# A change to a kernel

A Trainium2 kernel in raw Bass. Each change is traced through the code before it is run; then its result is given, and at the end why.

## The inputs

From the reference program:

~~~python
D_MODEL = 1024
BATCH = 1
SEQ = 512
DEPTH = 1
POOL_WIDTH = D_MODEL // 2
POOL_WINDOWS = (2, 4, 8, 16)
N_POOL_GROUPS = len(POOL_WINDOWS)
POOL_GROUP = POOL_WIDTH // N_POOL_GROUPS
N_HEADS = 8
HEAD_DIM = 64
ATTN_WIDTH = N_HEADS * HEAD_DIM
MOBA_BLOCK = 256
MOBA_TOPK = 3
Q_CHUNK = 32
D_FF = 4 * D_MODEL
N_BRANCHES = 2
IN_WIDTH = POOL_WIDTH + 3 * ATTN_WIDTH + N_BRANCHES * D_MODEL
EPS = 1e-6
NEG = -1e30
DEPTH_2 = 2
N_MIXERS = 2
N_DIFF_LAYERS = (DEPTH_2 + 1) // 2
N_SWA_LAYERS = DEPTH_2 // 2
DIFF_HEADS = 8
DIFF_HEAD_DIM = D_MODEL // DIFF_HEADS // 2
DIFF_Q_BLOCK = 128
SWA_Q_HEADS = 16
SWA_KV_HEADS = 4
SWA_GROUP = SWA_Q_HEADS // SWA_KV_HEADS
SWA_HEAD_DIM = D_MODEL // SWA_Q_HEADS
WINDOW = 128
SWA_BLOCK = WINDOW
ROPE_DIM = 64
ROPE_THETA = 10000.0
D_FF_2 = 2816
CONV_WIDTH = 3
PLE_DIM = 256
_drawn_inputs = setup_inputs
def setup_inputs(seed=0):
    out = dict(first_inputs(seed))
    for name, value in second_inputs(seed + 1).items():
        if name != "x":
            out[name + "_2"] = value
    return out
def setup_inputs(seed=0):
    import zlib
    import numpy as np
    out = dict(_drawn_inputs(seed))
    spreads = {}
    factors = {'norm_mix_pre': 3.202,
     'b_gate': 25.634,
     'pool_scale': 11.615,
     'norm_mix_post': 11.205,
     'norm_mlp_pre': 17.527,
     'norm_mlp_post': 13.638,
     'ple_norm_2': 52.101,
     'diff_lambda_2': 5.525,
     'diff_subln_2': 9.155,
     'swa_sinks_2': 29.904,
     'ffn_conv_b_2': 14.106,
     'attn_norm_2': 2.691,
     'ffn_norm_2': 5.331}
    for name, (base, spread) in spreads.items():
        noise = np.random.default_rng([zlib.crc32(name.encode()), seed]).standard_normal(out[name].shape)
        drawn = base * np.exp(spread * noise) if base else spread * noise
        out[name] = __import__('jax').numpy.asarray(drawn.astype(out[name].dtype))
    for name, factor in factors.items():
        out[name] = (out[name] * factor).astype(out[name].dtype)
    return out
~~~

## The kernel

This version passes the check below. Parts that the changes do not touch are left out, as marked.

~~~python
from contextlib import ExitStack
import numpy as np
import concourse.bass as bass
from concourse import mybir
F = mybir.dt.float32
R = mybir.dt.float32r
I32 = mybir.dt.int32
ACT = mybir.ActivationFunctionType
ALU = mybir.AluOpType
AX = mybir.AxisListType.X
S = 512
NC = 8
EPS = 1e-6
BIG = 3.0e38
NU = 6
LOOK = 4
NP = 3
# ... lines 18 to 36 left out
    def mark(self, key, by=1):
        self.n += by
        self.at[key] = self.n
        return self.sem, by
class Lane:
    def __init__(self, e):
        self.e, self.seen = e, {}
    def wait_ge(self, signal, key):
        value = 0 if isinstance(self.e, Count) else signal.at[key]
        if self.seen.get(signal.name, 0) < value:
            self.seen[signal.name] = value
            self.e.wait_ge(signal.sem, value)
class Count:
    def wait_ge(self, *a, **k):
        return self
# ... lines 52 to 54 left out
class Pool:
    def __init__(self, views):
        self.views, self.free = dict(enumerate(views)), [(i, ()) for i in range(len(views))]
    def get(self):
        assert self.free, "no buffer is free"
        i, events = self.free.pop(0)
        return i, self.views[i], tuple(events)
# ... lines 62 to 68 left out
    def take_back(self, first):
        gone = [x for x in self.free if x[0] >= first]
        self.free = [x for x in self.free if x[0] < first]
        assert len(gone) == len(self.views) - first
        for i, _ in gone:
            del self.views[i]
        return tuple(t for _, ts in gone for t in ts)
def program(nc, A, out):
    with ExitStack() as ctx:
        m = Machine(nc, ctx)
        units = Schedule(m, A, out, None).units
        table = Schedule(m, A, out, units).rows
# ... lines 81 to 92 left out
class Machine:
    def __init__(self, nc, ctx):
        def sb(name, shape, dt):
            return ctx.enter_context(nc.sbuf_tensor(name, shape, dt))
        self.ra = sb("ra", [128, 32, 2, S], R)
        self.h = sb("h", [128, NC, S], F)
        self.raw = sb("raw", [128, NP, 2, S], F)
        self.fa = sb("fa", [128, 8, S], F)
        self.tmp = sb("tmp", [128, NT, S], F)
        self.ssq = sb("ssq", [128, S], F)
        self.rb = sb("rb", [128, S], F)
        self.mask = sb("mask", [128, 642], F)
        self.rope = sb("rope", [128, 2, S], F)
        self.ident = sb("ident", [128, 128], F)
        self.ones = sb("ones", [128, 2], F)
        self.vec = sb("vec", [128, NV], F)
        self.sm = sb("sm", [128, 96], F)
        self.smi = sb("smi", [128, 4], I32)
        self.gbuf = sb("gbuf", [128, 4, S], F)
        self.cr = sb("cr", [128, S], F)[:, :]
        self.sr = sb("sr", [128, S], F)[:, :]
        self.banks = [ctx.enter_context(nc.psum_tensor(f"b{i}", [128, S], F)) for i in range(8)]
        self.parked = nc.dram_tensor("parked", (2, 128, NC, S), F, kind="Internal").ap()
# ... lines 116 to 119 left out
    def sig(self, name):
        return self.signals.setdefault(name, Signal(name))
    def hl(self, i):
        return self.ra[:, i, 0, :], self.ra[:, i, 1, :]
    def vc(self, name, i):
        return self.vec[:, V_COLS[name] + i:V_COLS[name] + i + 1]
STB = 7
# ... lines 127 to 133 left out
C2 = piece(TWO_PI - C1)
C3 = float(np.float32(TWO_PI - C1 - C2))
def sync_program(e, m, table):
    w = Lane(e)
    for n, (kind, a) in enumerate(table):
        if kind == "load":
            landed, dst, src, before = a
            for t in before:
# ... lines 142 to 151 stand in the diff
            e.dma_start(dst, src).then_inc(*parked.mark(n, 16))
        elif kind == "store":
            dst, src, scaled, stored = a
            w.wait_ge(*scaled)
            e.dma_start(dst, src).then_inc(*stored.mark(n, 16))
        elif kind == "stored":
            w.wait_ge(*a)
def gpsimd_program(e, m, table):
    w = Lane(e)
    w_high, w_low, low, els = (m.sig(k) for k in ("w_high", "w_low_p", "low_p", "elem_p"))
    for n, (kind, a) in enumerate(table):
        if kind == "constants":
            e.memset(m.ident[:, :], 0.0).then_inc(*els.mark((n, 0)))
            e.memset(m.ones[:, :], 1.0).then_inc(*els.mark((n, 1)))
# ... lines 166 to 173 stand in the diff
        elif kind == "rest" and a[4] == "p":
            dl, dh, src, rounded = a[:4]
            w.wait_ge(*rounded)
            e.tensor_tensor(dl, src, dh.bitcast(F), ALU.subtract).then_inc(*low.mark(n))
        elif kind == "sum_square" and a[3] == "p":
            q, squared, sum_ready = a[:3]
            w.wait_ge(*squared)
            w.wait_ge(*sum_ready)
            e.tensor_tensor(m.ssq[:, :], m.ssq[:, :], q, ALU.add).then_inc(*els.mark(n))
        elif kind == "rope" and a[6] == "p":
            sh, t1, sr = a[0], a[1], a[5]
            w.wait_ge(m.sig("rope_v"), (n, 0))
            w.wait_ge(*a[9])
            e.tensor_tensor(sh, sh, sr, ALU.mult).then_inc(*els.mark((n, 0)))
            w.wait_ge(m.sig("rope_v"), (n, 1))
            w.wait_ge(els, (n, 0))
            e.tensor_tensor(t1, t1, sh, ALU.add).then_inc(*els.mark(n))
        elif kind == "silu":
            z, y, conv = a
            w.wait_ge(m.sig("act"), n)
            e.tensor_tensor(y, y, z, ALU.mult).then_inc(*els.mark(n))
        elif kind == "normalize" and a[2] == "p":
            p, su, _, inverse = a
            w.wait_ge(*inverse)
            e.tensor_scalar(p, p, su, 1.0, ALU.mult, ALU.mult).then_inc(*els.mark(n))
def scalar_program(e, m, table):
    w = Lane(e)
    w_high, high, square, act, soft = (m.sig(k) for k in ("w_high", "high", "square", "act", "soft_a"))
    for n, (kind, a) in enumerate(table):
        if kind == "hold" and a[0] == "act":
            for t in a[1]:
                w.wait_ge(*t)
        elif kind == "warm":
# ... lines 207 to 213 stand in the diff
            e.activation(wh, src, ACT.Copy).then_inc(*w_high.mark(n))
        elif kind == "round":
            dst, src, made, free, scale = a
            for t in made + free:
                w.wait_ge(*t)
            if scale != 1.0:
                e.activation(src, src, ACT.Copy, scale=scale).then_inc(*high.mark((n, 0)))
                w.wait_ge(high, (n, 0))
# ... lines 222 to 238 left out
        elif kind == "copy_rb":
# ... lines 240 to 243 left out
            e.activation(m.rb[:, :], m.banks[STB][:, :], ACT.Copy).then_inc(*act.mark(n))
# ... lines 245 to 269 left out
        elif kind == "sigmoid":
            z, bias, made = a
            w.wait_ge(*made)
            if bias is None:
# ... lines 274 to 286 left out
        elif kind == "lambda":
            z, landed = a
            w.wait_ge(m.sig("stat_v"), (n, 1))
# ... lines 290 to 306 left out
def tensor_program(e, m, table):
    w = Lane(e)
    mm, score, turned, pv, stat = (m.sig(k) for k in ("mm", "score", "turned", "pv", "stat_t"))
    for n, (kind, a) in enumerate(table):
        if kind == "mm":
            (wh, wl), split_done, (xh, xl), x_ready, places, bank_free, start, stop = a
            for t in bank_free:
                w.wait_ge(*t)
            if split_done is not None:
# ... lines 316 to 318 left out
            for j, (b, c) in enumerate(places):
                ps = m.banks[b][:, :]
                e.matmul(ps, wh[:, c:c + 128], xh, start=start, stop=False)
                e.matmul(ps, wh[:, c:c + 128], xl, start=False, stop=False)
                last = e.matmul(ps, wl[:, c:c + 128], xh, start=False, stop=stop)
                if stop or j == len(places) - 1:
                    last.then_inc(*mm.mark((n, j)))
        elif kind == "hold" and a[0] == "pe":
            for t in a[1]:
                w.wait_ge(*t)
        elif kind == "score":
# ... lines 330 to 333 left out
            rr, qs, ks = slice(row, row + 64), slice(128 * i, 128 * i + 128), slice(lo, lo + nk)
# ... lines 335 to 337 left out
        elif kind == "turn":
# ... lines 339 to 341 left out
            for q in range(blocks):
                x = e.transpose(m.banks[b][:, 128 * q:128 * q + 128], src[:, 128 * q:128 * q + 128], m.ident[:, :])
            x.then_inc(*turned.mark(n))
        elif kind == "pv":
# ... lines 346 to 348 left out
            first = True
            for k, (_, kt, lo, hi) in enumerate(parts):
                vs = slice(128 * kt, 128 * kt + 128)
                ph, pl = (pt[z][:, kt, lo:hi] for z in range(2))
                dst = m.banks[b][:, 256 * pr + lo:256 * pr + hi]
                e.matmul(dst, vh[:, vs], ph, start=first, stop=False, skip_group_check=True)
                e.matmul(dst, vh[:, vs], pl, start=False, stop=False, skip_group_check=True)
                x = e.matmul(dst, vl[:, vs], ph, start=False, stop=k == len(parts) - 1, skip_group_check=True)
                first = False
            x.then_inc(*pv.mark(n))
        elif kind == "pv_halves":
# ... lines 360 to 362 left out
            for k, (_, kt, lo, hi) in enumerate(parts):
# ... lines 364 to 367 left out
            x.then_inc(*pv.mark(n))
        elif kind == "columns":
            parts, free = a[0], a[1]
            for t in free:
                w.wait_ge(*t)
            for k, (src, made) in enumerate(parts):
                w.wait_ge(*made)
                for i in range(4):
                    x = e.matmul(m.banks[STB][:, i:i + 1], src[:, 128 * i:128 * i + 128], m.ones[:, 0:1],
# ... lines 377 to 382 stand in the diff
            for t in free:
                w.wait_ge(*t)
            for q in range(4):
                x = e.matmul(m.banks[STB][:, 128 * q:128 * q + 128],
                             m.sm[:, col + q:col + q + 1].to_broadcast([128, 128]), m.ident[:, :],
                             start=True, stop=True)
            x.then_inc(*stat.mark(n))
        elif kind == "pool_mm":
# ... lines 391 to 394 left out
            e.matmul(ps, pwh[:, cs], gh, start=True, stop=False)
            e.matmul(ps, pwh[:, cs], gl, start=False, stop=False)
            e.matmul(ps, pwl[:, cs], gh, start=False, stop=True).then_inc(*mm.mark((n, 0)))
def vector_program(e, m, table):
    w = Lane(e)
    evac, low, soft, els, stat, rope = (m.sig(k) for k in ("evac", "low_v", "soft_v", "elem_v", "stat_v", "rope_v"))
    banks = m.banks
    for n, (kind, a) in enumerate(table):
# ... lines 403 to 408 stand in the diff
            e.tensor_tensor(dl, src, dh.bitcast(F), ALU.subtract).then_inc(*low.mark(n))
        elif kind == "input_low":
            (uh, ul), src, g, rounded, made, free = a
            w.wait_ge(*rounded)
            for t in made + free:
                w.wait_ge(*t)
            e.scalar_tensor_tensor(out=ul, in0=src, scalar=g, in1=uh.bitcast(F), op0=ALU.mult,
                                   op1=ALU.subtract).then_inc(*low.mark(n))
# ... lines 417 to 421 left out
        elif kind == "columns":
            D, col, sm_free, eps = a[2], a[3], a[4], a[5]
            x, y, s = banks[STB][:, 16:20], m.sm[:, col:col + 4], banks[STB][:, 32:36]
            w.wait_ge(m.sig("stat_t"), n)
            for t in sm_free:
                w.wait_ge(*t)
            if eps is None:
                e.tensor_scalar(x, banks[STB][:, 0:4], 1.0 / D, EPS, ALU.mult, ALU.add).then_inc(*stat.mark((n, 0)))
            else:
                w.wait_ge(*eps[1])
                e.scalar_tensor_tensor(out=x, in0=banks[STB][:, 0:4], scalar=1.0 / D, in1=eps[0], op0=ALU.mult,
# ... lines 433 to 439 left out
            for _ in range(3):
# ... lines 441 to 450 left out
        elif kind == "angles":
# ... lines 452 to 462 left out
            elif step == 4:
                x = e.tensor_scalar(n1, n1, MAGIC, None, ALU.subtract)
            elif step == 5:
                x = e.tensor_scalar(nh, n1, 2.0 ** -12, MAGIC, ALU.mult, ALU.add)
            elif step == 6:
                x = e.tensor_scalar(nh, nh, MAGIC, None, ALU.subtract)
# ... lines 469 to 482 left out
        elif kind == "sine":
            dst, r, reduced, which = a
            if which:
                w.wait_ge(m.sig("act"), n)
# ... lines 487 to 518 left out
        elif kind == "normalize" and a[2] == "v":
            p, su, _, inverse = a
# ... lines 521 to 536 left out
        elif kind in ("turn_low", "out_low"):
            dl, dh, src, rounded = a
            w.wait_ge(*rounded)
            e.tensor_tensor(dl, src, dh.bitcast(F), ALU.subtract).then_inc(*low.mark(n))
# ... lines 541 to 570 left out
        elif kind == "double":
# ... lines 572 to 575 left out
            e.tensor_tensor(dst[:, width:S], src[:, width:S], src[:, 0:S - width], ALU.add).then_inc(*els.mark((n, 0)))
            e.tensor_copy(dst[:, 0:width], src[:, 0:width]).then_inc(*els.mark(n))
        elif kind == "mean":
# ... lines 579 to 581 left out
            e.tensor_tensor(dst[:, 0:16], src[:, 0:16], m.vec[:, c:c + 16], ALU.mult).then_inc(*els.mark((n, 0)))
            w.wait_ge(els, (n, 0))
            e.tensor_tensor(dst[:, 0:16], dst[:, 0:16], x[:, 0:16], ALU.subtract).then_inc(*els.mark((n, 1)))
            e.scalar_tensor_tensor(out=dst[:, 16:S], in0=src[:, 16:S], scalar=1.0 / (2 << g), in1=x[:, 16:S],
                                   op0=ALU.mult, op1=ALU.subtract).then_inc(*els.mark(n))
# ... lines 587 to 602 left out
        elif kind == "residual_norm":
# ... lines 604 to 609 left out
            e.tensor_tensor(ps, y, banks[STB][:, :], ALU.mult).then_inc(*els.mark((n, 0)))
# ... lines 611 to 626 left out
        elif kind == "lambda":
            z, landed = a
            w.wait_ge(*landed)
# ... lines 630 to 635 left out
            w.wait_ge(m.sig("act"), n)
            e.tensor_tensor(m.lam, z[:, 387:388], z[:, 386:387], ALU.subtract).then_inc(*stat.mark((n, 2)))
# ... lines 638 to 640 left out
            e.tensor_scalar(m.sink8, m.vec[:, s:s + 16], 8.0, None, ALU.mult).then_inc(*stat.mark((n, 4)))
# ... lines 642 to 656 left out
        elif kind == "out_scale":
# ... lines 658 to 660 left out
            e.scalar_tensor_tensor(out=z, in0=z, scalar=m.subg, in1=banks[STB][:, :], op0=ALU.mult,
                                   op1=ALU.mult).then_inc(*els.mark(n))
        elif kind == "conv_two":
            y, z, left, right, one, times = a
            w.wait_ge(*one)
            e.scalar_tensor_tensor(out=y[:, 1:S], in0=z[:, 0:S - 1], scalar=left, in1=y[:, 1:S], op0=ALU.mult,
                                   op1=ALU.add).then_inc(*els.mark((n, 0)))
            w.wait_ge(els, (n, 0))
            e.scalar_tensor_tensor(out=y[:, 0:S - 1], in0=z[:, 1:S], scalar=right, in1=y[:, 0:S - 1], op0=ALU.mult,
                                   op1=ALU.add).then_inc(*els.mark((n, 1)))
            if times is not None:
# ... lines 672 to 682 left out
        elif kind == "final":
# ... lines 684 to 687 left out
            e.tensor_tensor(m.h[:, k, :], m.h[:, k, :], banks[STB][:, :], ALU.mult).then_inc(*els.mark(n))
def piece_time(n):
    return 0.16 + 0.53 * n / S
PSUM_READS = ("scaled_out", "scaled_q", "relu", "gated", "accumulate", "residual", "out_copy", "out_scale", "final",
              "out_low", "pool_scale")
def duration(kind, engine, a):
    if engine == "pe":
# ... lines 695 to 700 left out
        if kind in ("pv", "pv_halves"):
            return sum((3 if kind == "pv" else 2) * (0.109 if hi - lo == 128 else 0.12) for _, _, lo, hi in a[3])
        return 0.9
    if engine == "gp":
        return 0.6 if kind == "normalize" else 2.6 if kind == "rope" else 1.35
    if kind in ("row_max", "mask_min", "exp", "normalize", "turn_high", "turn_low", "combine"):
        n = a[1] if kind == "row_max" else a[0].shape[1] * (a[0].shape[2] if len(a[0].shape) == 3 else 1)
        n = S if kind in ("row_max", "combine") else n
# ... lines 709 to 711 left out
    if kind in ("reciprocal", "sum_ratio", "sink_column", "eps_sums"):
# ... lines 713 to 715 left out
    if kind in ("rope", "residual_norm", "fold_rope", "lambda"):
        return 1.5
    if kind == "conv_two":
        return 3.0 if a[5] is None else 3.7
# ... lines 720 to 722 left out
class Schedule:
    def __init__(self, m, A, out, units):
        self.m, self.plan, self.units, self.rows = m, units, [], []
        self.last = {}
        self.clock = dict(pe=0.0, ve=0.0, ac=0.0, gp=0.0)
        self.begun, self.ended = [], {}
        build(self, m, A, out)
    def row(self, kind, *args):
        self.rows.append((kind, args))
        self.begun.append(self.time_of(args))
        return len(self.rows) - 1
# ... lines 734 to 742 left out
    def done(self, engine, name, key):
        n = key[0] if isinstance(key, tuple) else key
        kind, args = self.rows[n]
        start = max(self.clock[engine], self.begun[n] + 0.06)
        took = duration(kind, engine, args)
        self.begun[n] = self.ended[(name, key)] = start + took
        self.clock[engine] = start + max(0.06, took - (0.0 if engine in ("pe", "gp") else 0.09))
        self.last[engine] = (self.m.sig(name), key)
        return self.last[engine]
    def now(self, engine):
        return (self.last[engine],) if engine in self.last else ()
class Flow:
    def __init__(self, sc):
        self.sc, self.products, self.waiting = sc, None, []
    def add(self, process):
        step = next(process, None)
        if step is not None:
# ... lines 760 to 763 left out
    def run(self, products):
        self.products = products
        sc, more = self.sc, True
        while self.waiting or more:
            ripe = []
            for entry in self.waiting:
                events = entry[2]()
                if events is not None:
                    ripe.append((sc.time_of(tuple(events)), entry))
            now = sc.clock["pe"]
# ... lines 774 to 790 left out
            self.resume(min(ripe, key=lambda x: x[0])[1])
def build(sc, m, A, out):
    h, fa, sm, banks, vec, hl, vc = m.h, m.fa, m.sm, m.banks, m.vec, m.hl, m.vc
    row, done, now, plan = sc.row, sc.done, sc.now, sc.plan
    rope, cr, sr = m.rope, m.cr, m.sr
    U_A = [hl(i) for i in range(8)]
    U_B = [hl(24 + i) for i in range(8)]
    U = list(U_A)
    WS = [hl(8 + i) for i in range(NU)]
# ... lines 800 to 806 stand in the diff
    landed_of = {}
    def put_weights(k):
# ... lines 809 to 823 stand in the diff
        u = st["used"]
        st["used"] += 1
        if u % 2 == 0:
            sc.units.append((name, idx // 2))
        if plan is None:
            return u, WS[u % NU], None
        assert plan[u // 2] == (name, idx // 2), (plan[u // 2], name, idx)
        while st["split"] < min(total, u + 1 + min(LOOK, 1 + u)):
            put_split(st["split"])
            st["split"] += 1
        return u, WS[u % NU], unit_tok[u]
    flow = Flow(sc)
    launch = flow.add
# ... lines 837 to 840 left out
    def banks_of(lb, n):
        if None in [bank_free[b] for b in lb[:n]]:
            return None
        bs = [rot(lb) for _ in range(n)]
# ... lines 845 to 848 left out
    def multiply(unit, places, x, freed, start, stop, evac=None):
# ... lines 850 to 852 left out
        unit_used[u] = done("pe", "mm", (n, len(places) - 1))
        if stop:
            for j, (b, _) in enumerate(places):
                evac(j, b, (m.sig("mm"), (n, j)))
    def linear(name, G, K, rhs, ntiles, evac, lb, first=0):
        kk = 4 // G
        base = first * K // 4
        for g in range(ntiles // G):
            got = banks_of(lb, G)
            while got is None:
# ... lines 863 to 865 left out
            for ku in range(K // kk):
                unit = next_unit(name, base + g * (K // kk) + ku)
                for q in range(kk):
                    k = ku * kk + q
                    while rhs(k) is None:
                        yield "idle"
                    places = tuple((b, (q * G + j) * 128) for j, b in enumerate(bs))
                    multiply(unit, places, rhs(k), freed, k == 0, k == K - 1,
                             lambda j, b, t: evac(first + g * G + j, b, t))
                    freed = ()
                    yield
    def linear_pairs(name, rhs, ntiles, evac, lb):
        for j in range(ntiles):
# ... lines 879 to 881 left out
            while got is None:
# ... lines 883 to 885 left out
            for k in range(2):
                while rhs(k) is None:
                    yield "idle"
                multiply(unit, ((b, (2 * k + j % 2) * 128),), rhs(k), freed, k == 0, k == 1,
                         lambda _, b, t: evac(j, b, t))
# ... lines 891 to 894 left out
    def take_back(first):
        gone, n = [], len(T.views) - first
        while True:
            gone += [x for x in T.free if x[0] >= first]
            T.free = [x for x in T.free if x[0] < first]
# ... lines 900 to 902 left out
        for i, _ in gone:
            del T.views[i]
        return tuple(t for _, ts in gone for t in ts)
    def parts_of(dst, src, made, eng, free, tell, scale=1.0):
# ... lines 907 to 911 left out
        tell(done("ve", "low_v", n) if eng == "v" else done("gp", "low_p", n))
    stat = dict(sum_free=(), rb_use=(), cols={})
    def rstd_cols(parts, D, col, eps=None):
        n = row("columns", tuple(parts), bank_free[STB], D, col, stat["cols"].get(col, ()), eps)
        done("pe", "stat_t", n)
        bank_free[STB] = stat["cols"][col] = (done("ve", "stat_v", n),)
        return stat["cols"][col][0]
    def spread(col, rooted):
        n = row("spread", col, rooted, bank_free[STB])
        bank_free[STB] = None
        return done("pe", "stat_t", n)
    def norm(slots, sums=None, rank=-3, keep=False, two=False):
        return dict(slots=slots, tok=[None] * NC, n=0, sum=None, rb=None, spread=None, last=False, sums=sums, rank=rank, keep=keep, two=two)
    def rhs_of(x):
        return lambda k: (*x["slots"][k], x["tok"][k]) if x["tok"][k] else None
    def square(x, src, made, then=None):
        yield 0, "ac", lambda: (made,) if x["n"] == 0 or (x["sum"] and T.free) else None
        x["n"] += 1
        if x["n"] == 1:
            x["sum"] = done("ac", "square", row("square_first", src, (made,), stat["sum_free"]))
            x["left"] = NC - 1
# ... lines 933 to 935 left out
        i, q, free = T.get()
# ... lines 937 to 943 left out
        eng = "v" if x["left"] == 1 else x["sums"] or ("p" if sc.clock["gp"] + 0.5 < sc.clock["ve"] else "v")
        n = row("sum_square", q, s, x["sum"], eng)
        x["sum"] = done("ve", "elem_v", n) if eng == "v" else done("gp", "elem_p", n)
# ... lines 947 to 950 left out
    def root(x, more=None):
        made = (x["sum"], more[2]) if more else (x["sum"],)
        yield x["rank"], "pe", lambda: None if bank_free[STB] is None else (*made, *bank_free[STB])
# ... lines 954 to 957 left out
        yield -4 if x["rank"] == -2 else -3, "pe", lambda: None if bank_free[STB] is None else (v, *bank_free[STB])
# ... lines 959 to 966 left out
        bank_free[STB] = (x["rb"],)
    def scaled(x, b, tok, need=3):
        yield 0, "v", lambda: (tok, x["rb"]) if x["rb"] and len(T.free) >= need else None
        i, z, free = T.get()
        v = done("ve", "evac", row("scaled_out", z, b, x["rb"], free, tok))
        bank_free[b] = stat["rb_use"] = (v,)
        return i, z, v
    nin = [0]
    def load(dst, src, *before, after=None):
        sig = m.sig(f"in{nin[0]}")
        nin[0] += 1
# ... lines 978 to 997 stand in the diff
        yield 0, "ac", lambda: (*h_tok[k], *free)
        rounded = done("ac", "high", row("input_high", uh, h[:, k, :], g, h_tok[k], tuple(free)))
        yield 0, "v", lambda: (rounded,)
        n = row("input_low", (uh, ul), h[:, k, :], g, rounded, h_tok[k], tuple(free))
        x["tok"][k] = (done("ve", "low_v", n),)
    def input_of(x, k, gain, free):
        launch(make_u(x, k, (gain[0], gain[1] + k), free))
        launch(square(x, h[:, k, :], h_tok[k][0]))
    def input_in_bank(x, k, gain, free, b, made):
# ... lines 1007 to 1010 left out
        h_tok[k] = (done("ac", "act", row("copy_out", h[:, k, :], b, made, ())),)
        launch(square(x, h[:, k, :], h_tok[k][0]))
        yield 0, "v", lambda: h_tok[k]
        n = row("input_low", (uh, ul), ps, g, h_tok[k][0], (made,), free)
        x["tok"][k] = (done("ve", "low_v", n),)
        bank_free[b] = (x["tok"][k][0], h_tok[k][0])
    def residual_in_bank(b, j, made):
        return done("ve", "evac", row("residual", banks[b][:, :], banks[b][:, :], h[:, j, :], (made,), h_tok[j]))
    t_rope = []
    def rope_table(which, shift, add):
        yield 0, "v", lambda: () if len(T.free) > 6 else None
        (i0, ang, f0), (i1, n1, f1), (i2, nh, f2), (i3, r, f3) = (T.get() for _ in range(4))
        v = load(ang.bitcast(I32), A["pos"], *f0)
        before = (*f1, *f2, *f3)
# ... lines 1025 to 1041 left out
    def outputs(name, part, ready, scores_done, evac, early):
        def add(j, b, tok):
            h_tok[j] = bank_free[b] = (done("ve", "evac", row("residual", h[:, j, :], banks[b][:, :], h[:, j, :], (tok,),
                                                             h_tok[j])),)
# ... lines 1046 to 1059 left out
        yield from linear_pairs(name + "d", lambda k: part(6 + k) if ready(6 + k) else None, 8, evac,
                                [*LB7, STB])
    heads_used, scored = set(), set()
    def heads(n, VT, span, O, PTb, P_of, p_done, rank0, per):
# ... lines 1064 to 1078 left out
        def turns_of(t):
            for i in range(4):
                def need():
                    if (t, i) not in p_done or bank_free[tbk[0]] is None or (t and (t - 1, i // 2) not in used):
# ... lines 1083 to 1094 left out
        def products_of(t):
            for pr in range(2):
                def need():
                    if (t, 2 * pr) not in small or (t, 2 * pr + 1) not in small or VT(t) is None:
                        return None
                    if pr == 0 and bank_free[obk] is None:
# ... lines 1101 to 1125 left out
    def attention_pairs(npairs, Q, KT, VT, span, c0, sinks, mask_of, slope, O, PTb, norm_on):
# ... lines 1127 to 1130 left out
        def soft(t, i, b, score):
# ... lines 1132 to 1148 left out
            else:
                yield 0, "gp", lambda: (r,)
                p_done[(t, i)] = done("gp", "elem_p", row("normalize", p, su, norm_on, r))
        def scores(p):
            for i in range(4):
                def need():
                    if len(PB.free) < 2 or None in (bank_free[sbk[0]], bank_free[sbk[1]]):
                        return None
                    if Q(2 * p) is None or KT(2 * p) is None:
# ... lines 1158 to 1165 left out
                for t in (2 * p, 2 * p + 1):
                    k, buf, free = PB.get()
# ... lines 1168 to 1187 left out
    def attention_diff(n, Q, KT, VT, span, O, PTb):
# ... lines 1189 to 1192 left out
        def soft(t, i, bs, score):
# ... lines 1194 to 1197 left out
            for c, b in enumerate(bs):
                nm = sm[:, 24 + 4 * k + c:25 + 4 * k + c]
                v = done("ve", "soft_v", row("row_max", nm, b, score[c], ()))
                parts.append((b, (a, pb)[c], nm, su[c], v,
                              ((*x["free"], *sum1_free.get(t % 2, ())), x["pb_free"])[c]))
# ... lines 1203 to 1206 left out
            e = (m.sig("soft_a"), (r, 1))
            sum1_tok[t] = sum1_tok.get(t, ()) + (e,)
# ... lines 1209 to 1214 left out
        def scores(t):
            for i in range(4):
                def need():
                    if not PB.free or not T.free or None in (bank_free[sbk[0]], bank_free[sbk[1]]):
                        return None
                    if Q(t) is None or KT(t) is None:
# ... lines 1221 to 1224 left out
                k, a, free = PB.get()
                ti, pb, tfree = T.get()
                bs, score = [], []
                for c in range(2):
                    b = rot(sbk)
                    qh, ql, _, qt = Q(t)
                    kh, kl, _, kt_ = KT(t)
# ... lines 1232 to 1250 left out
    def v_tile(x, dst, key, gate, halves=True):
        def process(b, tok):
            i, z, v = yield from scaled(x, b, tok, 5)
            yield 0, "pe", lambda: (v, *bank_free[tbk[0]]) if gate() and bank_free[tbk[0]] is not None else None
# ... lines 1255 to 1266 left out
        return lambda _, b, tok: launch(process(b, tok))
# ... lines 1268 to 1272 left out
    def rope_tile(dst, key, scale=1.0, gate=always, free=lambda: now("pe"), eng="p", low="p"):
        def process(b, tok):
            yield 0, "v", lambda: (tok, t_cr[0]) if t_cr[0] and len(T.free) >= 5 else None
            i, sh, f1 = T.get()
            j, t1, f2 = T.get()
            n = row("rope", sh, t1, b, tok, cr, sr, eng, f1, f2, t_cr[0])
            bank_free[b] = (done("ve", "rope_v", (n, 1)),)
            g = done("ve", "rope_v", n) if eng == "v" else done("gp", "elem_p", n)
# ... lines 1281 to 1286 left out
        return lambda _, b, tok: launch(process(b, tok))
    o_tok = {}
    def parts_of_head(slot, t):
        return m.ra[:, slot, :, :].rearrange("p a b -> p (a b)")[:, 128 * (t % 2):]
    def halves_of(slot):
        x = m.ra[:, slot, :, :].rearrange("p a b -> p (a b)").rearrange("p (k z f) -> p z k f", z=2, f=64)
        return x[:, 0, :, :], x[:, 1, :, :]
    def O1(t, pv_done):
        j, r = t // 2, 64 * (t % 2)
        oh, ol = (z[r:r + 64, :] for z in hl(OO + j))
        src, other = banks[obk][r:r + 64, :], banks[obk][64 - r:128 - r, :]
# ... lines 1298 to 1308 left out
        o_tok[j] = o_tok.get(j, ()) + (lo,)
# ... lines 1310 to 1318 left out
    def small_consts():
        yield 0, "v", lambda: () if len(T.free) > 4 else None
        i, z, free = T.get()
        n = row("lambda", z, load(z[:, 0:256], A["lam"], *free))
# ... lines 1323 to 1325 left out
    def layer_input(l, k, free):
        yield 0, "ac", lambda: () if len(T.free) > 4 else None
        i, z, f = T.get()
        t_p = load(z, A["p"][l][:, k, :], *f)
# ... lines 1330 to 1333 left out
    def park(l):
        def f(j, b, tok):
            def process():
                yield 0, "ac", lambda: (tok,) if len(T.free) > 2 else None
                i, z, free = T.get()
                c = done("ac", "act", row("copy_out", z, b, tok, free))
                bank_free[b] = (c,)
                sig = m.sig(f"parked{l}{j}")
                n = row("park", m.parked[l][:, j, :], z, c, sig)
                sc.begun[n] += 3.0
                parked[(l, j)] = (sig, n)
                T.release(i, (sig, n))
            launch(process())
        return f
    def layer_projection(l, lb):
        rp = lambda k: (*hl(24 + k), pts[(l, k)]) if (l, k) in pts else None
        yield from linear_pairs(f"p_p{l}", rp, 8, park(l), lb)
    OO = X0 + 6
    def first_block():
# ... lines 1353 to 1364 stand in the diff
            def process(b, tok):
                gate = lambda: j < 2 or j - 2 in scored
                if gain is None:
                    i, z, v = yield from scaled(u, b, tok, 5)
                else:
                    yield 0, "v", lambda: (tok, u["rb"]) if u["rb"] and len(T.free) >= 5 else None
                    i, z, free = T.get()
                    v = done("ve", "evac", row("scaled_q", z, b, gain, u["rb"], free, tok))
                    bank_free[b] = stat["rb_use"] = (v,)
# ... lines 1374 to 1378 left out
            return lambda _, b, tok: launch(process(b, tok))
        def pool_in(g):
            def process(b, tok):
                i0, x, v = yield from scaled(u, b, tok, 5)
                yield 0, "v", lambda: (v,) if len(T.free) > 3 else None
                (i1, y1, f1), (i2, y2, f2) = T.get(), T.get()
# ... lines 1385 to 1396 left out
            return lambda _, b, tok: launch(process(b, tok))
# ... lines 1398 to 1412 left out
        for j in range(1, 4):
            gate = lambda j=j: j < 2 or 2 * j - 3 in heads_used
            for name, ev in (("w_q", qk_tile(j, 0, qs(j))), ("w_k", qk_tile(j, 1, None)),
                             ("w_v", v_tile(u, VV + j % 2, ("v", j), gate))):
                yield from linear(name, 1, 8, rhs_u, 1, ev, lb, first=j - 1)
# ... lines 1418 to 1422 left out
        def pool_weights():
            yield 0, "ac", lambda: () if len(T.free) > 2 and 7 in heads_used else None
            i, raw, free = T.get()
            t = load(raw, A["pool_w"], *free)
# ... lines 1427 to 1429 left out
            yield from parts_of(pw_parts, raw, (t,), "v", lambda: now("pe"), tell)
        pool_done = {}
        def pool_product(g):
            yield 0, "pe", lambda: (*pw_tok, *p_in[g], *bank_free[LB7[0]]) if (
                pw_tok and g in p_in and T.free and bank_free[LB7[0]] is not None) else None
            b = rot(LB7)
            n = row("pool_mm", pw_parts, slice(128 * g, 128 * g + 128), hl(PY + g), b, (*bank_free[b], *pw_tok, *p_in[g]))
            t = done("pe", "mm", (n, 0))
            bank_free[b] = None
            i, z, free = T.get()
# ... lines 1440 to 1480 left out
        rhs_o1 = lambda k: (*hl(OO + k), o_tok[k]) if len(o_tok.get(k, ())) == 2 else None
# ... lines 1482 to 1484 left out
        yield from linear("w_gp", 2, 8, rhs_u, 2, evac_g(0), LB2, first=0)
        yield from linear("w_ga", 2, 8, rhs_u, 2, evac_g(8), LB2, first=0)
# ... lines 1487 to 1489 left out
        for jj in range(4):
            if jj:
                yield from linear("w_gp", 2, 8, rhs_u, 2, evac_g(0), LB7, first=2 * jj)
                yield from linear("w_ga", 2, 8, rhs_u, 2, evac_g(8), LB7, first=2 * jj)
            if jj == 3:
                t_u_free = now("pe")
            yield from linear("w_bp", 2, 4, rhs_p, 2, evac_bp, LB7, first=2 * jj)
            yield from linear("w_ba", 2, 4, rhs_o1, 2, evac_ba, LB7, first=2 * jj)
        rhs_m = lambda k: (*hl(MM[k]), m_tok[k]) if k in m_tok else None
        def post_norm(gain, nxt, u_free, spare):
            yn = norm(None, rank=-2, keep=True, two=True)
            u = norm(U_A, rank=-2 if nxt[0] == "attn" else -3)
            def residual(k):
                yield 0, "v", lambda: (yn["rb"], y_tok[k], *bank_free[spare[0]]) if yn["rb"] and (
                    bank_free[spare[0]] is not None) and (k < 2 or u["tok"][k - 2]) else None
# ... lines 1505 to 1509 left out
                if k + 1 < NC:
                    launch(residual(k + 1))
                else:
                    bank_free[STB] = (v,)
# ... lines 1514 to 1531 left out
        def evac_up(blk):
            def f(j, b, tok):
                q = j - 4 * blk
                def process():
                    if blk == 0:
                        yield 0, "ac", lambda: (tok,) if len(T.free) > 1 else None
                        i, z, free = T.get()
# ... lines 1539 to 1543 left out
                    else:
                        yield 0, "v", lambda: (tok, u2["rb"]) if u2["rb"] and len(T.free) > 1 else None
                        i, z, free = T.get()
# ... lines 1547 to 1556 left out
        def evac_acc(first, last, yn):
            def f(j, b, tok):
                if first:
                    y_tok[j] = done("ac", "act", row("copy_out", y_chunk(j), b, tok, h_tok[j]))
# ... lines 1561 to 1569 left out
        for blk in range(NB + 1):
# ... lines 1571 to 1576 left out
            if blk < NB:
                yield from linear("w_up", 4, 8, rhs_u2, 4, evac_up(blk), LB7, first=4 * blk)
            if blk == NB:
                yn3, u3 = post_norm("mlp_post", ("attn", 0), now("pe"), [4, 5, 6])
            if blk >= 1:
                yield from linear("w_down", 1, 4, rhs_a(blk - 1), 8, lambda j, bk, t, b=blk: evac_acc(b == 1, b == NB, yn3)(
                    j - 8 * (b - 1), bk, t), LB7, first=8 * (blk - 1))
# ... lines 1584 to 1586 left out
    def residual_to(nxt, u, free):
        def f(j, b, tok):
            v = done("ve", "evac", row("residual", h[:, j, :], banks[b][:, :], h[:, j, :], (tok,), h_tok[j]))
            h_tok[j] = bank_free[b] = (v,)
# ... lines 1591 to 1596 left out
    def second_block_diff(u):
# ... lines 1598 to 1602 left out
        def O2(t, pv_done):
            yield 0, "ac", lambda: (pv_done,) if T.free else None
            i, z, f1 = T.get()
# ... lines 1606 to 1608 left out
            j, q, f2 = T.get()
# ... lines 1610 to 1613 left out
            yield -5, "pe", lambda: None if bank_free[STB] is None else (sq, *bank_free[STB])
            v = rstd_cols(((q, sq),), 128.0, 12, (sm[:, 64:68], eps))
            T.release(j, *now("pe"))
            yield -5, "pe", lambda: None if bank_free[STB] is None else (v, *bank_free[STB])
# ... lines 1618 to 1620 left out
            bank_free[STB] = (w,)
# ... lines 1622 to 1625 left out
        attention_diff(8,
# ... lines 1627 to 1629 left out
                       lambda i: (0, S), O2, PT2)
# ... lines 1631 to 1635 left out
        for t in range(1, 8):
# ... lines 1637 to 1639 left out
            for name, ev in (("d_q", rope_tile(base, ("q2", t), 0.125, gate)), ("d_k", rope_tile(base + 1, ("k2", t), 1.0, gate)),
                             ("d_v", v_tile(u, VV + t % 2, ("v2", t), vgate, False)))[1 if t == 1 else 0:]:
                yield from linear(name, 1, 8, rhs_u, 1, ev, lb, first=t - (2 if name == "d_q" else 1))
# ... lines 1643 to 1648 left out
    def ffn2(l, u, slots, nxt_gain):
# ... lines 1650 to 1652 left out
        T.lend([cr, sr], *now("ve"), *now("gp"))
        pl = {}
        def fetch():
            yield 0, "ac", lambda: heads_end
            for j in range(0, NC, 2):
                pl[j] = pl[j + 1] = load(fa[:, j:j + 2, :], m.parked[l][:, j:j + 2, :], *heads_end, parked[(l, j)],
# ... lines 1659 to 1699 left out
        def up(b):
            G, off = (4, 4 * b) if b < 5 else (2, 20)
            sfx, fst = ("", 4 * b) if b < 5 else ("t", 0)
            for val in (False, True):
                ev = evac_conv(b, val)
                yield from linear(f"f_{'gv'[val]}{l}{sfx}", G, 8, rhs_u, G, lambda j, bk, t: ev(j - fst + off, bk, t),
                                  LB7, first=fst)
# ... lines 1707 to 1829 left out
    def whole():
# ... lines 1831 to 1834 left out
        x, _ = yield from ffn2(1, u, None, None)
# ... lines 1836 to 1937 left out
~~~

## The check

Each version is built for the chip and then run in the instruction-level simulator with its race detector on. The run must end, and the outputs must be finite and agree with the reference within bounds. A version can fail by a data race, a semaphore race, a deadlock, NaN or inf, wrong values, a read of memory that it has not written, or a refusal by the build. The simulator fills memory that was never written with NaN and refuses most reads of bytes that still belong to an earlier tile.

## Change 1, to the kernel above

~~~diff
--- before.py
+++ after.py
@@ -142,10 +142,10 @@
                 w.wait_ge(*t)
             e.dma_start(dst, src).then_inc(*landed.mark(n, 16))
         elif kind == "weights":
-            slot, src, split_of_slot, landed = a
-            if split_of_slot is not None:
-                w.wait_ge(*split_of_slot)
-            e.dma_start(m.raw[:, slot, :, :].rearrange("p a b -> p (a b)"), src).then_inc(*landed.mark(n, 16))
+            slot, units, src, split_of_slot, landed = a
+            for t in split_of_slot:
+                w.wait_ge(*t)
+            e.dma_start(m.raw[:, slot, units, :].rearrange("p a b -> p (a b)"), src).then_inc(*landed.mark(n, 16))
         elif kind == "park":
             dst, src, copied, parked = a
             w.wait_ge(*copied)
@@ -166,8 +166,8 @@
             w.wait_ge(els, (n, 0))
             e.affine_select(out=m.ident[:, :], in_=m.ident[:, :], compare_op=ALU.not_equal, fill=1.0, base=0,
                             pattern=[[-1, 128]], channel_multiplier=1).then_inc(*els.mark(n))
-        elif kind == "split":
-            src, (wh, wl), landed, unit_used = a
+        elif kind == "split" and a[4] == "p":
+            src, (wh, wl), landed, unit_used, _ = a
             w.wait_ge(*landed)
             w.wait_ge(w_high, n)
             e.tensor_tensor(wl, src, wh.bitcast(F), ALU.subtract).then_inc(*w_low.mark(n))
@@ -207,7 +207,7 @@
             w.wait_ge(*a[0])
             e.activation(m.sm[:, 94:95], m.ones[:, 0:1], ACT.Copy).then_inc(*act.mark(n))
         elif kind == "split":
-            src, (wh, wl), landed, unit_used = a
+            src, (wh, wl), landed, unit_used, _ = a
             w.wait_ge(*landed)
             if unit_used is not None:
                 w.wait_ge(*unit_used)
@@ -377,6 +377,11 @@
                                  start=k == 0 and i == 0, stop=k == len(parts) - 1 and i == 3,
                                  skip_group_check=True)
             x.then_inc(*stat.mark(n))
+        elif kind == "busy":
+            b, count = a
+            for q in range(count):
+                x = e.matmul(m.banks[b][:, 0:128], m.ident[:, :], m.ident[:, :], start=True, stop=True)
+            x.then_inc(*stat.mark(n))
         elif kind == "spread":
             col, rooted, free = a
             w.wait_ge(*rooted)
@@ -403,6 +408,11 @@
         if kind == "hold" and a[0] == "dve":
             for t in a[1]:
                 w.wait_ge(*t)
+        elif kind == "split" and a[4] == "v":
+            src, (wh, wl), landed, unit_used, _ = a
+            w.wait_ge(*landed)
+            w.wait_ge(m.sig("w_high"), n)
+            e.tensor_tensor(wl, src, wh.bitcast(F), ALU.subtract).then_inc(*m.sig("w_low_v").mark(n))
         elif kind == "rest" and a[4] == "v":
             dl, dh, src, rounded = a[:4]
             w.wait_ge(*rounded)
@@ -800,7 +810,7 @@
     X0 = 8 + NU
     bank_free = [()] * 8
     st = dict(split=0, used=0)
-    slot_split = [None] * NP
+    slot_split = [()] * NP
     unit_tok = {}
     unit_used = {}
     total = len(plan) * 2 if plan else 0
@@ -809,15 +819,19 @@
         slot = k % NP
         name, i = plan[k]
         sig = m.sig(f"raw{slot}")
-        landed_of[k] = (sig, row("weights", slot, A[name][i], slot_split[slot], sig))
+        landed_of[2 * k] = landed_of[2 * k + 1] = (sig, row("weights", slot, slice(0, 2), A[name][i], slot_split[slot], sig))
+    def put_first_weights(z):
+        name, i = plan[0]
+        sig = m.sig(f"first{z}")
+        landed_of[z] = (sig, row("weights", 0, slice(z, z + 1), A[name][i][:, S * z:S * z + S], (), sig))
     def put_split(u):
         k = u // 2
         slot = k % NP
-        n = row("split", m.raw[:, slot, u % 2, :], WS[u % NU], landed_of[k], unit_used.get(u - NU))
+        n = row("split", m.raw[:, slot, u % 2, :], WS[u % NU], landed_of[u], unit_used.get(u - NU), "p" if u else "v")
         done("ac", "w_high", n)
-        unit_tok[u] = done("gp", "w_low_p", n)
+        unit_tok[u] = done("gp", "w_low_p", n) if u else done("ve", "w_low_v", n)
         if u % 2:
-            slot_split[slot] = unit_tok[u]
+            slot_split[slot] = (unit_tok[u - 1], unit_tok[u])
             if k + NP < len(plan):
                 put_weights(k + NP)
     def next_unit(name, idx):
@@ -978,20 +992,27 @@
         n = row("load", sig, dst, src, before)
         sc.begun[n] = max(sc.begun[n], sc.clock["pe"]) + 3.5 if after is None else after
         return (sig, n)
+    if plan:
+        put_first_weights(0)
     h_tok = [(load(h[:, 0, :], A["x"][:, 0, :], after=0.0),)]
-    t_vec = load(vec[:, :], A["vec"], after=0.0)
+    t_gain = load(vec[:, 0:NC], A["vec"][:, 0:NC], after=0.0)
     for i, (a, b) in enumerate(((1, 2), (2, 4), (4, 6), (6, 8))):
-        if plan and i < NP:
+        if plan and i == 0:
+            put_first_weights(1)
+        elif plan and i < NP:
             put_weights(i)
-        h_tok += [(load(h[:, a:b, :], A["x"][:, a:b, :], after=(1.0, 3.0, 6.0, 7.5)[i]),)] * (b - a)
+        h_tok += [(load(h[:, a:b, :], A["x"][:, a:b, :], after=(0.5, 3.0, 5.0, 6.5)[i]),)] * (b - a)
+    t_vec = load(vec[:, NC:], A["vec"][:, NC:], after=7.5)
     t_cst = load(m.mask[:, 0:S], A["alibi"])
     n = row("constants")
     row("warm", (m.sig("elem_p"), (n, 1)))
     t_id = done("gp", "elem_p", n)
     row("hold", "pe", (t_id,))
+    done("pe", "stat_t", row("busy", STB, 17))
+    sc.clock["pe"] = 0.0
     row("hold", "dve", (t_id,))
-    row("hold", "act", (t_vec,))
-    row("hold", "dve", (t_vec,))
+    row("hold", "act", (t_gain,))
+    row("hold", "dve", (t_gain,))
     def make_u(x, k, gain, free):
         uh, ul = x["slots"][k]
         g = vc(*gain)
@@ -1353,12 +1374,20 @@
         nonlocal OO
         QK, VV, OO, PY, PT1 = X0, X0 + 4, X0 + 6, X0 + 10, X0 + 14
         u = norm(U_A, "v", -2)
+        if plan:
+            put_split(0)
+            st["split"] = 1
         launch(make_u(u, 0, ("mix_pre", 0), ()))
         while u["tok"][0] is None:
             yield "idle"
         launch(square(u, h[:, 0, :], h_tok[0][0]))
         for k in range(1, NC):
             input_of(u, k, ("mix_pre", 0), ())
+        def vectors():
+            yield 0, "v", lambda: (t_vec,) if u["n"] == NC else None
+            row("hold", "dve", (t_vec,))
+            row("hold", "act", (t_vec,))
+        launch(vectors())
         rhs_u = rhs_of(u)
         p_in = {}
         def qk_tile(j, which, gain):
~~~

### Trace

1. Hunks in order.
- Sync "weights": the row gains `units`, and waits become a loop over tokens. Touches `m.raw[:, slot, units, :]`.
- GpSimd "split": only rows with `a[4] == "p"`.
- Scalar "split": unpacks five fields.
- Tensor "busy": `count` matmuls into `m.banks[b][:, 0:128]`, increments `stat_t`.
- Vector "split" for "v": writes `wl`, increments new `w_low_v`.
- `slot_split` starts as `()` per slot.
- `landed_of` is keyed by unit; `put_first_weights(z)` uses `first0`, `first1`. `put_split` chooses the engine.
- Startup: weight half 0 first, `vec` split at column NC=8, new load order, busy row on bank 7, holds on `t_gain`.
- `first_block`: `put_split(0)` early; process `vectors()` adds holds on `t_vec`.

2. Weights by hand. `put_first_weights(0)` writes raw[:,0,0:1,:], flattened to [128,512], from `A[name][i][:, 0:512]`; z=1 writes raw[:,0,1:2,:] from columns 512:1024. The full form flattened (a b) as 2x512, so the halves have the same meaning. The loop gives i=0 the second half, i=1 slot 1, i=2 slot 2, and i=3 nothing. All three slots are filled, each half on its own semaphore, so two DMAs in flight do not share a count.

3. Does unit u find its landing token? Units 0 and 1 use `first0` and `first1`. `put_weights(1)` sets keys 2 and 3, `put_weights(2)` keys 4 and 5, and k=3 keys 6 and 7. `put_split(u)` reads `landed_of[u]`. In the first pass `plan` is None and all these calls are skipped. A middle unit such as 7 has slot 0 and raw[:,0,1], which the k=3 transfer wrote. Keys agree.

4. Can k=3 overwrite raw slot 0 while unit 0 is still being read? Its readers are Scalar (high part) and now Vector (low part), while unit 1's low is on GpSimd. `slot_split[slot] = (unit_tok[u - 1], unit_tok[u])` holds `w_low_v` and `w_low_p`; sync waits for both. Each low wait follows `w_high` of the same row, so Scalar's reads are covered too. For later slots both tokens are GpSimd's. `raw0` now starts with k=3 and its count is taken from marks, so nothing expects the old first 16.

5. Split on Vector: `w.wait_ge(*landed)`, then wait on `w_high` at n, then `tensor_tensor(wl, src, wh.bitcast(F), subtract)`. Both inputs are SBUF at partition 0, the same form as the printed "rest" instruction; no quadrant mismatch arises. WS[0] is hl(8), apart from U_A at 0..7. The matmul receives `unit_tok[0]` as `split_done`; its wait lies in left-out lines 316-318, untouched and fed a token of the same form. Unit 6 reuses WS[0]: Scalar waits `unit_used[0]`, and GpSimd waits Scalar's `w_high`. No overwrite is exposed there.

6. Can one row be split twice or not at all? `put_split(0)` then `st["split"] = 1`; `next_unit` starts its loop at 1 for u=0, with limit min(total, 0+1+1)=2, so unit 1 follows. A row with "p" is skipped by Vector, one with "v" by GpSimd. Exactly one low writer exists per unit.

7. Deadlock at startup? The sync queue issues first0, x[0], gain, first1 and the rest with `before` empty. Scalar holds on `t_gain`, then waits first0, produces `w_high`; Vector waits gain, first0, `w_high`. Scalar's split needs nothing from Vector or PE. The chain ends at unconditional DMAs.

8. The busy row. Ident is fp32 [128,128] in SBUF, output 512 bytes per partition in bank 7, within one bank. `row("hold", "pe", (t_id,))` precedes it, and `t_id` is the mark on `affine_select`, so ident is complete. All 17 have start and stop true. Does any other engine touch bank 7 meanwhile? Vector's first printed access there is "columns", after `w.wait_ge(m.sig("stat_t"), n)` for a later PE row. The Trainium skill (PSUM) says matmul writes land in issue order, so that wait also covers the busy row.

9. Does busy leave bits that spoil the column sums? "columns" has `start=k == 0 and i == 0`; by the PSUM page that clears the whole bank over the written quadrants. Columns 1..3 then overwrite at k=0 and add afterwards. Stale values in columns 0..127 are not added. `stat_t` gains one increment with its own key, and counted keys shift together.

10. Scheduling side: `done` for busy sets `last["pe"]` to a valid token, then the PE clock returns to 0. These are estimates only; real waits come from tokens. Slices as row arguments already occur in "pool_mm". `time_of` and the rest of `duration` are left out.

11. Now `vec`. Columns 0..7 are ordered by `t_gain`; the rest arrive under `t_vec`. The first users are `vc("mix_pre", k)` for k=0..7. Are they columns 0..7? `V_COLS` is left out; the diff's `vec[:, 0:NC]` is consistent only with mix_pre at 0, which the page cannot confirm.

12. Who reads columns 8 onward before the new holds? `vectors()` is ripe when `u["n"] == NC`, at about t=7.5. `scaled_q` and pool "mean" need `u["rb"]`, which follows the complete sum, spread and copy. Gates come later still. At the eighth square the process becomes eligible, while sum, columns, reciprocal, spread and `copy_rb` are still to be scheduled. The resume rule in 774-790 is left out, yet the dependency distance favours `vectors()`.

13. A harder reader: "lambda" does `tensor_scalar(m.sink8, m.vec[:, s:s + 16], ...)` on Vector with a need of only `len(T.free) > 4`, and waits for its own load. If launched before `u["n"]` reaches 8, that read could come ahead of the holds on `t_vec`. Its launch site and that of the rope table are left out; they serve the second block, so a late launch is natural. This stays open.

14. Do both reading engines get the hold? `row("hold", "dve", (t_vec,))` and `row("hold", "act", (t_vec,))` are both emitted. No printed GpSimd or PE instruction reads `vec`. The two DMAs into `vec` write disjoint columns.

15. Weighing: raw buffers, splits, bank 7 and semaphores all close on printed lines. The riskiest new access is any read of `vec` past column 7, closed for the first block's printed users by the `u["n"] == NC` holds ahead of work needing `u["rb"]`. The remaining danger is a hidden early reader, which would show as a race with the second `vec` load. The forecast is a pass.

Verdict before the run: it passes the check (chance of passing: 80 in 100).

### Result

The version passed the check.

## Why change 1 passed

A near version failed with a data race:

~~~text
RaceCondition: Single-core race (core 0)
WRITE(raw) without proper synchronization with prior op READ(raw) which is DVE instruction #1, but this WRITE is only synchronized with DVE instructions through #0. The current op is SDMA packets on HWDGE queue of SP (qSPDynamicHW) engines 0,1,2,3,4,5,6,7,8,9,10,11,12,13,14,15 (#12 on engine 0).
Prior Instruction I-17197 : DVE TensorTensor wait:S[w_high]>=1 out=[dt.float32r@ra_set+8704:[[32768, 128], [1, 512]]] in=[dt.float32@raw_set:[[3072, 128], [1, 512]], dt.float32@ra_set+8192:[[32768, 128], [1, 512]]] op=AluOpType.subtract  update:S[w_low_v]++1
[cut]
~~~

From that version to this one:

~~~diff
--- before.py
+++ after.py
@@ -144,6 +144,6 @@
         elif kind == "weights":
             slot, units, src, split_of_slot, landed = a
-            if split_of_slot is not None:
-                w.wait_ge(*split_of_slot)
+            for t in split_of_slot:
+                w.wait_ge(*t)
             e.dma_start(m.raw[:, slot, units, :].rearrange("p a b -> p (a b)"), src).then_inc(*landed.mark(n, 16))
         elif kind == "park":
@@ -811,5 +811,5 @@
     bank_free = [()] * 8
     st = dict(split=0, used=0)
-    slot_split = [None] * NP
+    slot_split = [()] * NP
     unit_tok = {}
     unit_used = {}
@@ -823,6 +823,6 @@
     def put_first_weights(z):
         name, i = plan[0]
-        sig = m.sig("raw0")
-        landed_of[z] = (sig, row("weights", 0, slice(z, z + 1), A[name][i][:, S * z:S * z + S], None, sig))
+        sig = m.sig(f"first{z}")
+        landed_of[z] = (sig, row("weights", 0, slice(z, z + 1), A[name][i][:, S * z:S * z + S], (), sig))
     def put_split(u):
         k = u // 2
@@ -832,5 +832,5 @@
         unit_tok[u] = done("gp", "w_low_p", n) if u else done("ve", "w_low_v", n)
         if u % 2:
-            slot_split[slot] = unit_tok[u]
+            slot_split[slot] = (unit_tok[u - 1], unit_tok[u])
             if k + NP < len(plan):
                 put_weights(k + NP)
~~~

Slot 0 of `raw` is the place most easily broken. Unit 0's low part is now computed on Vector and unit 1's on GpSimd, so two engines do the last reads of that slot before the k=3 weights are loaded over it.

`slot_split[slot] = (unit_tok[u - 1], unit_tok[u])` keeps both tokens, and `for t in split_of_slot:` makes the sync queue wait for `w_low_v` and `w_low_p` before its `dma_start`. Each low subtract itself waits on `w_high` of its row, so these waits cover Scalar's reads too.

The near version stored `slot_split[slot] = unit_tok[u]` and waited once. For slot 0 that is unit 1's GpSimd token, which says nothing about Vector. The message shows this: I-17197 is a DVE TensorTensor that waits `S[w_high]>=1`, reads `raw_set` from offset 0 for 512 elements in rows of 3072, and updates `w_low_v`. That is unit 0's subtract. The WRITE comes from the SP queue and was ordered only through DVE #0. The writer's row is not named; it is likely the k=3 load of slot 0. The deciding rule, that a write must be ordered after every earlier reader of the bytes, is in the message. How the near version behaves on a chip is not run.

The trace in hindsight. The forecast was right. Step 4 decided it: it found one Vector token and one GpSimd token for slot 0, and the sync wait on both; the near version lacked the Vector token and the wait on it. The near version also put both halves of the first weights on one semaphore, `raw0`, where this one has `first0` and `first1`; step 2 checked that point, and the message does not report it. Step 15 ranked reads of `vec` past column 7 as the riskiest access; the near run shows that the `raw` slot was the tested weak point. Step 11 (`V_COLS`), step 12 (the resume rule), step 13 (the launch site of "lambda"), step 10 (`time_of`) and step 5 (the matmul's wait) rested on left-out lines. The pass settles for the simulator that no early `vec` read raced in this schedule. It settles nothing about the chip.

To carry over. When one half of a buffer's readers moves to another engine, check that the next write of that buffer waits for the last reader on each engine; a single token saved from the last unit covers only its own engine and what that engine waited for.
